# A change to a kernel

A Trainium2 kernel in raw Bass. Each change is traced through the code before it is run; then its result is given, and at the end why.

## The inputs

From the reference program:

~~~python
D_MODEL = 1024
BATCH = 1
SEQ = 128
DEPTH = 2
DEC_BATCH = 1
DEC_SEQ = 512
PAST_LEN = 128
GRID_W = 64
N_BRANCH = 3
BR_W = 512
HY_W = 512
HY_ORDER = 2
HY_SHORT = 3
HY_BANDS = 16
HY_POS_DIM = 1 + 2 * HY_BANDS
HY_FFN = 64
DA_HEADS = 4
DA_HEAD_DIM = 64
DA_V_DIM = 2 * DA_HEAD_DIM
MLA_HEADS = 8
MLA_NOPE = 64
MLA_ROPE = 32
MLA_V = 64
MLA_Q_LORA = 384
MLA_KV_LORA = 256
ROPE_BASE = 10000.0
Q_BLOCK = 128
ALPHA = (2 * DEPTH) ** 0.25
BETA = (8 * DEPTH) ** -0.25
LN_EPS = 1e-5
RMS_EPS = 1e-6
IN_SIZES = (3 * HY_W,
            2 * DA_HEADS * DA_HEAD_DIM,
            2 * DA_HEADS * DA_HEAD_DIM,
            DA_HEADS * DA_V_DIM,
            MLA_Q_LORA,
            MLA_KV_LORA,
            MLA_ROPE,
            N_BRANCH * BR_W,
            N_BRANCH * D_MODEL)
IN_SPLITS = tuple(int(v) for v in np.cumsum(IN_SIZES)[:-1])
D_IN = int(sum(IN_SIZES))
kernel_name = 'hybrid_hyena_diffattn_mla_dit_step'
~~~

The reference program's inputs, by name, type and shape:

~~~text
x_prompt: float32 [1, 128, 1024]
x_sample: float32 [1, 512, 1024]
c: float32 [1, 1024]
cache_diff_k: float32 [1, 2, 128, 2, 4, 64]
cache_diff_v: float32 [1, 2, 128, 4, 128]
cache_mla_ckv: float32 [1, 2, 128, 256]
cache_mla_krope: float32 [1, 2, 128, 32]
c_ctx: float32 [1024]
w_mod: float32 [2, 1024, 3072]
b_mod: float32 [2, 3072]
w_in: float32 [2, 1024, 8352]
hy_conv_w: float32 [2, 3, 1536]
hy_conv_b: float32 [2, 1536]
hy_ffn_w1: float32 [2, 33, 64]
hy_ffn_b1: float32 [2, 64]
hy_ffn_w2: float32 [2, 64, 64]
hy_ffn_b2: float32 [2, 64]
hy_ffn_w3: float32 [2, 64, 2048]
hy_sin_freq: float32 [2, 2, 64]
hy_log_decay: float32 [2, 2048]
hy_skip: float32 [2, 2, 512]
da_lambda: float32 [2, 4, 64]
da_subln: float32 [2, 128]
mla_q_norm: float32 [2, 384]
mla_w_uq: float32 [2, 384, 768]
mla_kv_norm: float32 [2, 256]
mla_w_ukv: float32 [2, 256, 1024]
w_branch: float32 [2, 3, 512, 1024]
w_out: float32 [2, 1024, 1024]
ln_g: float32 [2, 1024]
ln_b: float32 [2, 1024]
~~~

## The kernel

This version passes the check below. Parts that the changes do not touch are left out, as marked.

~~~python
import math
from contextlib import ExitStack
import numpy as np
import concourse.bass as bass
from concourse import mybir
DEPTH, D, LAT, CTX, PAST = 2, 1024, 512, 128, 128
NTOK = LAT + CTX
HALF = NTOK // 2
KD = D // 128
NT = NTOK // 128
HY, HY_FFN, POS = 512, 64, 33
CT = HY // 128
GRID_W = 64
DAH, DHD, DAV = 4, 64, 128
MH, MN, MR, MV = 8, 64, 32, 64
QL, KVL = 384, 256
NKEY = PAST + NTOK
LKEY = PAST + LAT
ALPHA = (2 * DEPTH) ** 0.25
LN_EPS, RMS_EPS = 1e-5, 1e-6
# ... lines 21 to 27 left out
MAGIC = 1.5 * 2 ** 23
# ... lines 29 to 34 stand in the diff
def vec(vecs, name):
# ... lines 36 to 38 left out
LAG = 2
def attention_steps(tag, heads, fillers, before=None, behind=None, full=False):
    steps, units, taken = [], [(h, t) for h in range(heads) for t in range(NT)], 0
# ... lines 42 to 51 left out
        upto = min(t, 3) + 1 + 4 * h if full else len(fillers) * (u + 1) // len(units)
# ... lines 53 to 57 left out
def path_steps(n):
# ... lines 59 to 70 stand in the diff
class ModSteps:
# ... lines 72 to 74 left out
        steps = []
# ... lines 76 to 82 left out
    def take(self, n):
        self.done += n
        return MODS[self.l][self.done - n:self.done]
def start_steps(ahead, inside):
    s = [("ht", c) for c in range(4)] + ahead + [("two", 0)]
    for c in range(4, KD):
        s += [("ht", c), ("two", c - 3)] + inside.get(c - 3, [])
    return s + [("two", kk) for kk in range(5, KD)]
def layer_steps(l):
    if l == 0:
        p = [("pmod", g) for g in range(4)]
        f = [("ffn", 0), ("ffn", 1)] + [("filt", t) for t in range(NT)] + [("fdft", i) for i in range(5)]
        rows = [("pmrow", g) for g in range(4)]
        s = [("lam", 0)] + f[:1] + rows[:1] + f[1:2] + rows[1:2] + p[:1] + rows[2:3] + p[1:2] + f[2:4] + rows[3:] + p[2:3]
        s += f[4:5] + p[3:] + start_steps([], {2: f[5:6], 4: f[6:7]})
# ... lines 98 to 104 stand in the diff
        convs = [("conv", 4 + 4 * o + c) for c in range(4)]
# ... lines 106 to 133 left out
    mods = ModSteps(l)
    for c, step in enumerate(path_steps(2)):
        s += [step] + ([("cload", 0)] if c == 0 else []) + mods.loads() + mods.take(MOD_PATH[l][c])
# ... lines 137 to 150 stand in the diff
    if kind in first:
# ... lines 152 to 158 stand in the diff
    TILE_AT.setdefault((l_, kind_, i_), g_)
NW = 3
NP = 5
SPLIT = [(kind, i) for kind, i in STEPS[0] if owned(kind, i)]
NSPLIT = len(SPLIT)
SPLIT_AT = {step: n for n, step in enumerate(SPLIT)}
# ... lines 165 to 170 left out
JOBS = {
# ... lines 172 to 218 left out
    "ml_score": lambda u: [("ml_exp", u + 1)],
# ... lines 220 to 227 stand in the diff
           fab_ready=10, odd_ready=6, spec_ready=12, ctx_spec=4, zt_ready=6, y_ready=2, z_ready=8, th_ready=36, gate_used=36,
# ... lines 229 to 235 stand in the diff
        rest = None
        for kind, i in STEPS[l]:
# ... lines 238 to 254 left out
def upto_table():
    table = {}
# ... lines 257 to 266 stand in the diff
    return table
UPTO = upto_table()
LOW_DVE = [[SPLIT_AT["conv", 4 + c] for c in range(5)], [SPLIT_AT["path", c] for c in range(4)] + [SPLIT_AT["qk", c] for c in range(2)]]
# ... lines 270 to 276 stand in the diff
# ... lines 277 to 296 left out
    negt = np.stack([-lin_lat[t] for t in tok] + [-lin_ctx], 1).astype(f)
# ... lines 298 to 306 left out
    lam = np.stack([[0.8 - 0.6 * math.exp(-0.3 * l), 0.2 + 0.6 * math.exp(-0.3 * l)] for l in range(DEPTH)])
# ... lines 308 to 313 left out
def build(nc, A, O):
# ... lines 315 to 317 left out
    AX = mybir.AxisListType.X
# ... lines 319 to 322 left out
    with ctx:
        at = [(nc.sbuf_base + 31) // 32 * 32]
        def sb(name, shape, dtype=f32, over=None):
            if over is None:
                over = at[0]
                at[0] += -(-int(np.prod(shape[1:])) * 4 // 32) * 32
                assert at[0] <= nc.sbuf_usable_end, name
            return nc.alloc_sbuf_tensor_at(name, shape, dtype, offset=over)
        Hh_at = at[0]
# ... lines 332 to 338 stand in the diff
        Wl = sb("Wl", [128, 2, KD, 128], f32r)
        cpad = sb("cpad", [128, KD, 32], over=Wl_at)
        MG = sb("MG", [128, KD * NTOK])
# ... lines 342 to 344 left out
        BR = sb("BR", [128, 2 * CT * NTOK], over=br_at)
# ... lines 346 to 348 left out
        ident, ones = fixed[:, 0:128], fixed[:, 128:256]
        rope_m = sb("rope_m", [128, 2, LAT])
        negt, hmask = fixed[:, 256:261], fixed[:, 261:266]
        ccol = sb("ccol", [128, KD, 2])
        csig = fixed[:, 266:282].rearrange("p (a b) -> p a b", b=2)
        modcs = sb("modc", [128, 2, 3 * KD, 2])
        fold = sb("fold", [128, KD, 2])
        bmods = fixed[:, 282:330].rearrange("p (a b) -> p a b", a=DEPTH)
# ... lines 357 to 361 left out
        fvec = vec(vecs, "hy_ffn")
# ... lines 363 to 375 stand in the diff
        WORK = 20640
        work = sb("work", [128, WORK])
        def area(base, off, *dims):
            n = int(np.prod(dims))
            ap = base[:, off:off + n]
            if len(dims) == 1:
                return ap
            names = "abcd"[:len(dims)]
            return ap.rearrange(f"p ({' '.join(names)}) -> p {' '.join(names)}",
                                **{c: d for c, d in zip(names, dims)})
        pmrow = area(work, 12816, 4, 128)
        ln_gc, ln_bc = vec(vecs, "ln_g"), vec(vecs, "ln_b")
        ZP = LAT + 2
# ... lines 389 to 395 stand in the diff
# ... lines 396 to 401 left out
        decay = area(work, 17936, 2, HY)
        oddb = area(work, 18960, 2, HY)
# ... lines 404 to 409 stand in the diff
        inv = area(MG, 2048, 2, 4, 128)
# ... lines 411 to 425 left out
        msd = raw[:, 0, 0:NTOK]
# ... lines 427 to 438 left out
# ... lines 439 to 445 stand in the diff
# ... lines 446 to 448 left out
        X = area(work, 0, NT, D)
        lng = area(work, 5120, D)
        lnb = area(work, 6144, D)
        MGh = sb("MGh", [128, KD, NTOK], f32r, over=work_at + 4 * 7168)
        MGl = sb("MGl", [128, KD, NTOK], f32r, over=work_at + 4 * 12288)
# ... lines 454 to 460 stand in the diff
        def sem(name):
            sems[name] = ctx.enter_context(nc.semaphore(name))
            return sems[name]
# ... lines 464 to 467 left out
        pmod_here = [sem(f"first_modulation_here{i}") for i in range(NP)]
        x_saved = sem("x_saved")
# ... lines 470 to 476 stand in the diff
        small_here = sem("small_here")
        filter_here = sem("filter_weights_and_decays_here")
# ... lines 479 to 484 left out
        ln_here = sem("ln_weights_here")
# ... lines 486 to 493 left out
        def after(name, l, count):
            return sems[name], l * PER[name] + count
# ... lines 496 to 498 left out
        def filled(l, kind, i, j=0):
            s, u, _ = SLOT[l, kind, i, j]
            return full[s], u + 1
        def full_of(l, kind, i, j=0):
            return full[SLOT[l, kind, i, j][0]]
        def freed(l, kind, i, j=0):
            before = SLOT[l, kind, i, j][2]
            return (sems[before[0]], before[1]) if before else (consts_here, 16 * N_CONSTS)
# ... lines 507 to 509 left out
        def slot(l, kind, i, j=0):
            return PS[SLOT[l, kind, i, j][0]]
        def halves(ap):
            return ap.rearrange("p (a b) -> p a b", a=2)
        def two(ps, n=HALF, p=128):
            return ps[0:p, :].rearrange("p (a b) -> p a b", a=2)[:, :, 0:n]
        block = ctx.enter_context(nc.Block())
        N_CONSTS, N_SMALL, N_FILTER, N_DA, N_ML = 2, 2, 2, 3, 4
        @block.sync
        def _(sp):
# ... lines 520 to 569 left out
            for l in range(DEPTH):
                for kind, i in STEPS[l]:
# ... lines 572 to 614 left out
# ... lines 615 to 628 stand in the diff
# ... lines 629 to 637 left out
        def _(pe):
# ... lines 639 to 658 left out
            def project_two(l, kk):
                pe.wait_ge(*after("h_lo", l, kk + 1))
                for i in range(2):
# ... lines 662 to 668 left out
                    if kk == 0:
                        pe.wait_ge(*after("w_lo", l, i + 1))
                    for out, t in outs:
# ... lines 672 to 687 stand in the diff
            def dft(l, kind, i, srcs, terms):
                pe.wait_ge(*freed(l, kind, i))
# ... lines 690 to 725 left out
            for l in range(DEPTH):
                for kind, i in STEPS[l]:
# ... lines 728 to 758 left out
                    elif kind in ("ffn", "nffn"):
# ... lines 760 to 762 left out
                        if i == 0:
                            pe.wait_ge(small_here, 16 * N_SMALL * (at_ + 1))
                            pe.wait_ge(feats_here, 16 * (at_ + 1))
# ... lines 766 to 774 stand in the diff
                        pe.wait_ge(*freed(l, kind, i))
# ... lines 776 to 961 left out
                    elif kind == "ml_pv":
                        if i == 0:
                            pe.wait_ge(*after("mv_ready", l, 3))
                        pe.wait_ge(*after("ml_pt", l, NT * (i + 1)))
# ... lines 966 to 976 stand in the diff
        def _(act):
            def link(ins):
                chain["act"] += 1
                ins.then_inc(act_chain, 1)
                act.wait_ge(act_chain, chain["act"])
            def copy(out, in_, scale=1.0):
                return act.activation(out, in_, ACT.Copy, scale=scale)
# ... lines 984 to 1000 left out
# ... lines 1001 to 1012 stand in the diff
                        split += 1
# ... lines 1014 to 1017 left out
                    elif kind == "mload":
# ... lines 1019 to 1021 left out
                        act.dma_start(modw[mod_buffer(l, i)], A["w_mod_rows"][len(MODS[0]) * l + i])\
                           .then_inc(mod_here[mod_buffer(l, i)], 16)
# ... lines 1024 to 1034 stand in the diff
                            act.wait_ge(*filled(l, kind, i))
# ... lines 1036 to 1049 left out
                    elif kind == "conv":
                        at_ = ("two", 0, i) if i < 2 else (kind, i)
                        act.wait_ge(*filled(l, *at_))
                        ps = slot(l, *at_)
# ... lines 1054 to 1060 stand in the diff
                        copy(r[:, 1:1 + HALF], ps[:, 0:HALF])
# ... lines 1062 to 1065 left out
                    elif kind == "taps":
# ... lines 1067 to 1073 stand in the diff
                            act.wait_ge(*after("decay_used", l, i))
                            act.activation(decay, expld[:, :, o, :], ACT.Exp, scale=negt[:, t:t + 1]).then_inc(sems["decay_ready"], 1)
# ... lines 1076 to 1165 left out
                    elif kind == "cc":
# ... lines 1167 to 1169 left out
                        for b in range(2):
                            last = copy(mkT[64:96, b, 0:PAST], ps[0:MR, 512:640])
# ... lines 1172 to 1178 stand in the diff
                        copy(stc[:, 0:KVL], ps[:, 0:KVL])
                        copy(stc[:, KVL:KVL + MR], ps[:, 512:512 + MR]).then_inc(sems["sc_ready"], 1)
# ... lines 1181 to 1223 left out
                        copy(Y[p:p + 64, i // 2, LAT:NTOK], ps[0:64, LAT:NTOK]).then_inc(sems["ml_o"], 1)
                    elif kind == "wo":
# ... lines 1226 to 1233 left out
                        copy_ = lambda o_, i_, s_: act.activation(o_, i_, ACT.Copy, scale=s_)
# ... lines 1235 to 1243 stand in the diff
                chain["dve"] += 1
                ins.then_inc(dve_chain, 1)
                dve.wait_ge(dve_chain, chain["dve"])
            signalled = {}
            def own(name):
                signalled[name] = signalled.get(name, 0) + 1
                return sems[name], signalled[name]
            TT, TS, STT = dve.tensor_tensor, dve.tensor_scalar, dve.scalar_tensor_tensor
# ... lines 1252 to 1254 left out
            def wide(v, n):
                return v.rearrange("p (m c) -> p m c", c=1).to_broadcast([128, n, 2])
# ... lines 1257 to 1259 left out
            def da_weights(l, u):
# ... lines 1261 to 1264 left out
                link(TS(e[:, 0, 0:n], e[:, 0, 0:n], s[:, 4:5], None, ALU.mult))
# ... lines 1266 to 1276 stand in the diff
                n, s, e = keysn(u), st[:, u % (LAG + 1)], Em[u % (LAG + 1)]
                dve.wait_ge(*after("ml_exp", l, u + 1))
# ... lines 1279 to 1284 stand in the diff
# ... lines 1285 to 1293 left out
            for l in range(DEPTH):
                for kind, i in STEPS[l]:
# ... lines 1296 to 1303 left out
                                .then_inc(sems["ss_ready"], 1)
                    elif kind in ("gmod", "nmod"):
# ... lines 1306 to 1318 left out
                        if (kind, i) == ("gmod", KD - 1):
                            gates = modcs[:, l % 2, 2 * KD:3 * KD, :]
                            TT(gates, gates, wide(bmods[:, l, 2 * KD:3 * KD], KD), ALU.add).then_inc(sems["g_ready"], 1)
                    elif kind == "lam":
# ... lines 1323 to 1340 stand in the diff
                        if i == 0:
                            dve.wait_ge(*after("ss_ready", l, 2 * KD))
# ... lines 1343 to 1363 left out
                    elif kind in ("ffn", "nffn"):
                        dve.wait_ge(*filled(l, kind, i))
                        ps = slot(l, kind, i)
# ... lines 1367 to 1374 stand in the diff
                            link(STT(a, k, -part, a, ALU.mult, ALU.add))
                        TS(a, a, math.pi - 1e-6, -(math.pi - 1e-6), ALU.min, ALU.max).then_inc(sems["farg_ready"], 1)
# ... lines 1377 to 1548 left out
                    elif kind == "dasq":
                        dve.wait_ge(*after("da_o", l, i + 1))
                        TT(sqd[:, i % 2], OT[:, i], OT[:, i], ALU.mult).then_inc(sems["da_sq"], 1)
# ... lines 1552 to 1560 stand in the diff
                        dve.reciprocal(msd, msd).then_inc(sems["da_rc"], 1)
                        dve.wait_ge(*own("da_rc"))
# ... lines 1563 to 1574 left out
                    elif kind == "kr":
# ... lines 1576 to 1586 left out
# ... lines 1587 to 1599 stand in the diff
# ... lines 1600 to 1614 left out
                    elif kind == "ml_score":
                        dve.wait_ge(*filled(l, kind, i))
                        softmax_max(slot(l, kind, i), keysn(i), st[:, i % (LAG + 1), 0:1]).then_inc(sems["ml_max"], 1)
                        dve.wait_ge(*own("ml_max"))
                        if i:
# ... lines 1620 to 1655 stand in the diff
                return pool.tensor_tensor(out, in_, high.bitcast(f32), ALU.subtract)
            def low_part(l, n):
                g = TILE_AT[(l, *SPLIT[n])]
# ... lines 1659 to 1664 stand in the diff
                minus(Wl[:, n % 2, 0:k, :], W[:, g % NW, 0:k, :], Wh[:, n % 2, 0:k, :])\
                    .then_inc(sems["w_lo"], 1)
            for l in range(DEPTH):
                split = 0
# ... lines 1669 to 1706 left out
def laid_out(x):
# ... lines 1708 to 1714 left out
    rows = lambda a: np.broadcast_to(a.reshape(DEPTH, 1, -1), (DEPTH, 128, a[0].size))
    first = np.pad(x["hy_ffn_w1"], ((0, 0), (0, HY_FFN - POS), (0, 0)))
    return {
        "fixed": np.concatenate([k["ident"], np.ones((128, 128), np.float32), k["negt"], k["hmask"],
# ... lines 1719 to 1725 stand in the diff
# ... lines 1726 to 1755 left out
~~~

## The check

Each version is built for the chip and then run in the instruction-level simulator with its race detector on. The run must end, and the outputs must be finite and agree with the reference within bounds. A version can fail by a data race, a semaphore race, a deadlock, NaN or inf, wrong values, a read of memory that it has not written, or a refusal by the build. The simulator fills memory that was never written with NaN and refuses most reads of bytes that still belong to an earlier tile.

## Change 1, to the kernel above

~~~diff
--- before.py
+++ after.py
@@ -29,6 +29,9 @@
 PI_HI, PI_MID = 6.28125, 0.0019350051879882812
 PI_LO = TWO_PI - PI_HI - PI_MID
 SLOTS = 4
+SPLIT_T = 384
+BLOCKS = {"xt": range(NT), "xta": range(3), "xtb": range(3, NT)}
+STATS = {3: (0, 0, 512), 6: (1, 512, 896), 7: (2, 896, 1024)}
 VECS = [("ln_g", KD), ("ln_b", KD), ("hy_conv_w", 36), ("hy_conv_b", 12), ("hy_skip", 8), ("hy_ffn", 4), ("da_subln", 1),
         ("mla_q_norm", 3), ("mla_kv_norm", 2)]
 NVEC = sum(n for _, n in VECS)
@@ -59,12 +62,12 @@
     return [("path", CT * n + c) for c in range(CT)]
 def merge_steps(n):
     return [(kind, KD * n + d) for d in range(KD) for kind in ("mgate", "mbranch")]
-MOD_PATH, MOD_MERGE, MOD_OUT = ((0, 1, 1, 1), (0, 0, 1, 1)), ((2, 1, 2, 1, 2, 1, 2, 1), (1,) * 6 + (0, 0)), ((0, 1, 2, 1, 2, 1, 2, 0), (0,) * 8)
+MOD_PATH, MOD_MERGE, MOD_OUT = ((0, 1, 1, 1), (0, 0, 1, 1)), ((2, 1, 2, 1, 2, 1, 2, 1), (1,) * 6 + (0, 0)), ((2, 2, 2, 1, 1, 1) + (0,) * 6, (0,) * 12)
 MODS = [[("gmod", g) for g in range(KD)] + [("nmod", g) for g in range(2 * KD if l < DEPTH - 1 else 0)] for l in range(DEPTH)]
 EARLY = [sum(MOD_PATH[l]) + sum(MOD_MERGE[l]) for l in range(DEPTH)]
 assert all(EARLY[l] + sum(MOD_OUT[l]) == len(MODS[l]) for l in range(DEPTH))
 def mod_buffer(l, m):
-    return 0 if l else m % 3 if m < EARLY[0] else 3 + (m - EARLY[0]) % 5
+    return 0 if l else m % 3 if m < EARLY[0] else (3, 4, 0, 5)[(m - EARLY[0]) % 4]
 def mod_user(l, m):
     users = [(a, n) for a in range(DEPTH) for n in range(len(MODS[a])) if mod_buffer(a, n) == mod_buffer(l, m)]
     return users.index((l, m)), users
@@ -98,7 +101,7 @@
         s += [("conv", 0), ("conv", 1), ("fdft", 0), ("fdft", 1), ("conv", 2), ("fdft", 2), ("conv", 3), ("fdft", 3), ("fdft", 4)]
     else:
         f = [("filt", t) for t in range(NT)]
-        s = [("lam", 0)] + start_steps([], {2: f[:1], 4: f[1:2]})
+        s = start_steps([("lam", 0)], {2: f[:1], 4: f[1:2]})
         s += f[2:3] + [("conv", 0), ("conv", 1)] + f[3:4] + [("conv", 2)] + f[4:] + [("conv", 3)]
         s += [("fdft", i) for i in range(5)]
     for o in range(2):
@@ -137,14 +140,19 @@
     for d in range(KD):
         gate, branch = merge_steps(2)[2 * d:2 * d + 2]
         s += [gate] + mods.loads() + [branch] + mods.take(MOD_MERGE[l][d])
-    for d in range(KD):
-        s += [("wo", d)]
-        if d:
-            s += [("xt", d - 1)]
-        s += mods.take(MOD_OUT[l][d])
-        if l < DEPTH - 1:
-            s += {3: [("nffn", 0)], 4: [("nsin", 0)], 5: [("nffn", 1)], 6: [("nsin", 1)]}.get(d, [])
-    return s + [("xt", KD - 1), ("ln", 0)]
+    last = l == DEPTH - 1
+    between = [[], [("xt", 0)], [("xt", 1)], [("xt", 2)], [("xt", 3)], [("xta", 4)], [("xta", 5)], [("xta", 6)],
+               [("xta", 7), ("lna", 0)], [("xtb", 4), ("lnx", 0)], [("xtb", 5), ("lnx", 1)], [("xtb", 6)]]
+    if not last:
+        between[7].append(("nhigh", 0))
+        between[8] = [("xta", 7), ("nhigh", 1), ("lna", 0)]
+        between[9] += [("nlam", 0), ("nexp", 0)]
+        between[10] += [("nexp", 1)]
+    for n, (step, behind) in enumerate(zip([("wo", d) for d in range(4)] + [(half, d) for half in ("woa", "wob") for d in range(4, KD)], between)):
+        s += [step] + behind + mods.take(MOD_OUT[l][n])
+        if not last:
+            s += {3: [("nffn", 0)], 4: [("nsin", 0)], 6: [("nffn", 1)], 7: [("nsin", 1)]}.get(n, [])
+    return s + [("xtb", 7), ("lnb", 0), ("lnx", 2), ("lnb", 1), ("lnx", 3), ("lnx", 4)] + [("nlow", 1)] * (not last)
 STEPS = [layer_steps(l) for l in range(DEPTH)]
 def owned(kind, i):
     first = {"conv": T_HY, "path": T_PATH, "mgate": T_MERGE, "qk": T_Q, "v": T_V, "dqkv": T_DQ, "kr": T_KR}
@@ -152,7 +160,7 @@
         return [("in", first[kind] + i)]
     if kind == "mbranch":
         return [("br", i)]
-    return [("out", i)] if kind == "wo" else []
+    return [("out", i)] if kind in ("wo", "woa") else []
 STREAM = [(l, kind, i, key) for l in range(DEPTH) for kind, i in STEPS[l] for key in owned(kind, i)]
 TILE_AT = {}
 for g_, (l_, kind_, i_, _) in enumerate(STREAM):
@@ -220,8 +228,18 @@
     "ml_ptrans": lambda u: [("ml_pt", u + 1)],
     "ml_pv": lambda h: [("ml_o", h + 1)],
     "wo": lambda d: [("r_ready", d + 1)],
+    "woa": lambda d: [("r_ready", d + 1)],
+    "wob": lambda d: [("r_ready", d + 5)],
     "xt": lambda d: [("x_part", d + 1)],
-    "ln": lambda d: [],
+    "xta": lambda d: [("x_part", d + 1)],
+    "xtb": lambda d: [("x_part", d + 5)],
+    "lna": lambda d: [],
+    "lnb": lambda d: [],
+    "lnx": lambda t: [],
+    "nlam": lambda i: [],
+    "nexp": lambda i: [],
+    "nhigh": lambda i: [],
+    "nlow": lambda i: [],
 }
 PER = dict(row_ready=4, px_ready=4, ln_scaled=5, ss_ready=2 * KD, g_ready=KD + 1, h_f32=4, h_act=4, h_hi=8, h_lo=8, br_f32=12, br_hi=12, mg_hi=8, mg_ready=8,
            w_hi=NSPLIT, w_lo=NSPLIT, up_ready=12, tap_ready=12, conv_ready=12, farg_ready=2, hid_ready=2, decay_ready=10, decay_used=10,
@@ -229,7 +247,7 @@
            raw_ready=12, qk_ready=8, kc_ready=1, sk_ready=1, v_ready=4, da_max=40, da_exp=40, da_p=20, da_pt=20,
            da_o=4, da_sq=4, da_ms=4, da_rt=1, da_rc=1, da_n=4, c_raw=5, c_sq=5, kr_raw=1, cc_ready=2, kr_ready=1, m_ms=2, m_rt=1, m_rc=1,
            pad_ready=1, lam_sum=1, lam_exp=1, c_ready=2, sc_ready=1, mv_ready=3, mqr_raw=2, mqn_ready=8, mq_ready=8, mk_ready=8, ml_max=40, ml_exp=40, ml_p=40,
-           ml_pt=40, ml_o=8, r_ready=8, x_part=8, ln_var=1, ln_rt=1, x_ready=5)
+           ml_pt=40, ml_o=8, r_ready=12, x_part=12, ln_var=2, ln_rt=2, ln_shift=1, x_ready=5)
 def slot_table():
     table, at, uses, last = {}, 0, [0] * SLOTS, [None] * SLOTS
     for l in range(DEPTH):
@@ -257,10 +275,13 @@
     for l in range(DEPTH):
         steps = [(n, step) for n, step in enumerate(STEPS[l]) if step[0] not in ("gmod", "nmod", "cload", "mload")]
         places = [n for n, (_, step) in enumerate(steps) if step in SPLIT_AT]
-        table[l, STEPS[l].index(("ht" if l == 0 else "lam", 0))] = 2
+        table[l, STEPS[l].index(("ht", 0))] = 2
         for n, (a, b) in list(enumerate(zip(places, places[1:])))[1:]:
             near = b - a <= 2 or (SPLIT[n][0] == "conv" and b - a <= 3) or SPLIT[n] == ("qk", 0)
-            table[l, steps[a if near else a + 1][0]] = n + 2
+            if n + 2 < NSPLIT and SPLIT[n + 2][0] == "woa":
+                table[l, steps[places[n - 1] + 1][0]] = n + 2
+            else:
+                table[l, steps[a if near else a + 1][0]] = n + 2
         table[l, STEPS[l].index(("inv", 4))] = SPLIT_AT["qk", 2] + 1
         early = SPLIT_AT["conv", 8]
         table[l, STEPS[l].index(("conv", 6))] = early + 1
@@ -270,7 +291,7 @@
 LOW_BETWEEN = {("inv", 2): SPLIT_AT["conv", 9], ("conv", 9): SPLIT_AT["conv", 10], ("conv", 10): SPLIT_AT["conv", 11]}
 LOWS = LOW_DVE[0] + list(LOW_BETWEEN.values()) + LOW_DVE[1]
 def low_by_vector(l, n):
-    return n in LOWS or (l == 0 and n in (0, 1))
+    return n in LOWS or n in (0, 1)
 def constants():
     f = np.float32
     pos_row = np.repeat(np.arange(LAT // GRID_W), GRID_W).astype(f)
@@ -332,7 +353,9 @@
         Hh = sb("Hh", [128, KD, NTOK], f32r)
         Hl = sb("Hl", [128, KD, NTOK], f32r)
         pmod_w = sb("pmod_w", [128, NP, 2, KD, 128], over=Hh_at)
-        late_w = sb("late_modulation_w", [128, 5, D], over=Hh_at + 4 * 5120)
+        Oh = sb("Oh", [128, 4, KD, 128], f32r, over=Hh_at)
+        Ol = sb("Ol", [128, 4, KD, 128], f32r, over=Hh_at + 4 * 4096)
+        late_w = sb("late_modulation_w", [128, 2, D], over=Hh_at + 4 * 8192)
         W = sb("W", [128, NW, KD, 128])
         Wh = sb("Wh", [128, 2, KD, 128], f32r)
         Wl_at = at[0]
@@ -363,13 +386,11 @@
         subln = vec(vecs, "da_subln")
         qn = vec(vecs, "mla_q_norm")
         kvn = vec(vecs, "mla_kv_norm")
-        fw = sb("fw", [HY_FFN, 2, 2 * HY_FFN])
-        fw1, fw2 = fw[0:POS, 0, :], fw[:, 1, :]
+        fw = sb("fw", [128, 2, HY_FFN])
         lp = small[:, NVEC:NVEC + 4 * DHD].rearrange("p (a b) -> p a b", a=4)
         lpj = sb("lpj", [128, 2, DHD])
         lamc = small[:, NVEC + 4 * DHD:NVEC + 4 * DHD + 8]
         st = sb("st", [128, LAG + 1, 8])
-        lnst = sb("lnst", [128, NT, 2, 6])
         lnmv = sb("lnmv", [128, NT, 2])
         lnr = sb("lnr", [128, NT])
         work_at = at[0]
@@ -389,7 +410,7 @@
         V4 = area(work, 0, CT, 642)
         G4 = area(work, 2568, CT, 642)
         feats = area(work, 5136, NTOK)[0:POS]
-        rr = area(work, 5776, 2, NTOK)
+        rr = area(work, 5776, 2, HALF)
         zT = area(work, 5136, NT, HY)
         tB, tC = area(work, 5136, 1024), area(work, 6160, 1024)
         PM = area(work, 7696, 2, 2, 1024)
@@ -404,6 +425,7 @@
         fwdc = area(BR, 4736, 2, 128)
         invc = area(MG, 4800, 2, 128)
         w3 = area(BR, 0, 2, HY)
+        lnst, lnsh = area(BR, 4992, NT, 3, 6), area(BR, 5088, 1)
         expld = area(BR, 2048, 2, 2, HY)
         hid = area(BR, 4096, NTOK)
         fwd = area(MG, 0, 5, 2, 128)
@@ -439,7 +461,7 @@
         wuq = area(work, 18176, 3, 768)
         sqm = area(work, 0, 3, NTOK)
         stc = area(work, 1920, KVL + MR)
-        msm = area(work, 12672, NTOK)
+        msm = area(work, 12672, HALF)
         cc = area(work, 17216, KVL)
         ckr = area(work, 17472, MR)
         krs = raw[0:MR, 0, 0:NTOK]
@@ -454,7 +476,7 @@
         rT = raw
         crow, csg = area(BR, 1024, D)[0:2], th[:].rearrange("p a b -> p (a b)")[0:2, 0:D]
         cb = area(work, 18432, 2, D)
-        modw = [area(work, off, D) for off in (17408, 5120, 6144)] + [late_w[:, n, :] for n in range(5)]
+        modw = [area(work, off, D) for off in (17408, 5120, 6144)] + [late_w[:, n, :] for n in range(2)] + [area(MG, 3072, D)]
         mod_early, mod_late = raw[:].rearrange("p a b -> p (a b)")[:, 0:D], area(BR, 1024, D)
         PS = [ctx.enter_context(nc.psum_tensor(f"PS{i}", [128, 1024], f32)) for i in range(SLOTS)]
         sems = {}
@@ -470,7 +492,7 @@
         c_rows = sem("c_rows_ready")
         c_saved = sem("c_rows_saved")
         c_here = sem("c_rows_here")
-        mod_here = [sem(f"modulation_weights_here{i}") for i in range(8)]
+        mod_here = [sem(f"modulation_weights_here{i}") for i in range(6)]
         consts_here = sem("consts_here")
         rope_here = sem("rope_here")
         x_here = sem("x_here")
@@ -615,14 +637,14 @@
                     if (kind, i) == ("conv", 2) and l == 0:
                         layer_tables(0, 3)
                         sp.dma_start(rope_m[:], A["rope_m"]).then_inc(rope_here, 16)
-                    if kind == "wo" and i >= 2 and l < DEPTH - 1:
+                    if kind in ("wo", "woa") and i >= 2 and l < DEPTH - 1:
                         if i == 2:
                             sp.wait_ge(*after("mg_ready", l, KD))
                             sp.wait_ge(*filled(l, "mbranch", 3 * KD - 1))
                             sp.wait_ge(*mod_done(l, EARLY[l] - 1))
                         for part in ((0,), (), (1, 2), (3,), (), ())[i - 2]:
                             layer_tables(l + 1, part)
-                        upto = (0, 0, 3, 5, 6, 7, 8, 9)
+                        upto = (0, 0, 4, 4, 6, 8, 9, 9)
                         for n in range(EARLY[l] + upto[i - 1], EARLY[l] + upto[i]):
                             at_, users = mod_user(l, n)
                             if at_:
@@ -672,16 +694,31 @@
                         last = pe.matmul(out, Wl[:, i, kk, :], Hh[:, kk, t], start=False, stop=kk == KD - 1)
                     if kk == KD - 1:
                         last.then_inc(full_of(l, "two", 0, i), 1)
+            def project_half(l, kind, d):
+                n = SPLIT_AT["woa", d]
+                ps = slot(l, kind, d)
+                t, width = (slice(0, SPLIT_T), SPLIT_T) if kind == "woa" else (slice(SPLIT_T, NTOK), NTOK - SPLIT_T)
+                pe.wait_ge(*after("w_hi", l, n + 1))
+                pe.wait_ge(*freed(l, kind, d))
+                for kk in range(KD):
+                    pe.matmul(ps[:, 0:width], Oh[:, d - 4, kk, :], MGh[:, kk, t], start=kk == 0, stop=False)
+                    pe.matmul(ps[:, 0:width], Oh[:, d - 4, kk, :], MGl[:, kk, t], start=False, stop=False)
+                pe.wait_ge(*after("w_lo", l, n + 1))
+                for kk in range(KD):
+                    last = pe.matmul(ps[:, 0:width], Ol[:, d - 4, kk, :], MGh[:, kk, t], start=False, stop=kk == KD - 1)
+                last.then_inc(full_of(l, kind, d), 1)
             def sums(ps, i, squares):
-                for a in range(2):
-                    for k, sq in enumerate(squares):
-                        last = pe.matmul(ps[32 * i:32 * i + 32, 512 * a:512 * a + HALF], ones[:, 0:32],
+                for k, sq in enumerate(squares):
+                    for a in range(2):
+                        r = 64 * (i % 2) + 32 * a
+                        last = pe.matmul(ps[r:r + 32, 0:HALF], ones[:, 0:32],
                                          sq[:, HALF * a:HALF * a + HALF], start=k == 0, stop=k == len(squares) - 1)
                 return last
             def spread(ps, i, rows):
                 for a in range(2):
-                    last = pe.matmul(ps[:, 512 * a:512 * a + HALF], ones[32 * i:32 * i + 1, :],
-                                     rows[32 * i:32 * i + 1, HALF * a:HALF * a + HALF], start=True, stop=True)
+                    r, c = 64 * (i % 2) + 32 * a, HALF * (i // 2)
+                    last = pe.matmul(ps[:, 512 * a:512 * a + HALF], ones[r:r + 1, :], rows[r:r + 1, c:c + HALF],
+                                     start=True, stop=True)
                 return last
             def transpose(out, in_, p=128):
                 return pe.transpose(out, in_, ident[0:p, 0:p])
@@ -766,9 +803,11 @@
                         else:
                             pe.wait_ge(*after("hid_ready", at_, 1))
                         for a in range(2):
-                            last = pe.matmul(ps[:, 512 * a:512 * a + HALF],
-                                             fw2 if i else fw1,
-                                             (hid[0:HY_FFN] if i else feats)[:, HALF * a:HALF * a + HALF], start=True, stop=True)
+                            r = slice(HY_FFN * a, HY_FFN * a + HY_FFN)
+                            if i == 0:
+                                last = pe.matmul(ps[r, 0:HALF], fw[0:POS, 0, :], feats[:, HALF * a:HALF * a + HALF], start=True, stop=True)
+                            else:
+                                last = pe.matmul(ps[r, 0:HALF], fw[r, 1, :], hid[r, 0:HALF], start=True, stop=True)
                         last.then_inc(full_of(l, kind, i), 1)
                     elif kind == "filt":
                         o, t = divmod(i, NT)
@@ -966,11 +1005,13 @@
                         values(l, kind, i, Vm, MV * i, MV, PTm, PTmc[:, i % 2])
                     elif kind == "wo":
                         project(l, kind, i, MGh, MGl, KD)
-                    elif kind == "xt":
-                        pe.wait_ge(*freed(l, kind, i))
-                        ps = slot(l, kind, i)
-                        pe.wait_ge(*after("r_ready", l, i + 1))
-                        for t in range(NT):
+                    elif kind in ("woa", "wob"):
+                        project_half(l, kind, i)
+                    elif kind in ("xt", "xta", "xtb"):
+                        pe.wait_ge(*freed(l, kind, i))
+                        ps = slot(l, kind, i)
+                        pe.wait_ge(*after("r_ready", l, i + 5 if kind == "xtb" else i + 1))
+                        for t in BLOCKS[kind]:
                             last = transpose(ps[:, 128 * t:128 * t + 128], rT[:, i % 2, 128 * t:128 * t + 128])
                         last.then_inc(full_of(l, kind, i), 1)
         @block.scalar
@@ -1001,12 +1042,15 @@
             def high_part(l, n):
                 g = TILE_AT[(l, *SPLIT[n])]
                 act.wait_ge(w_here[g % NW], 16 * (g // NW + 1))
+                if SPLIT[n][0] == "woa":
+                    copy(Oh[:, SPLIT[n][1] - 4], W[:, g % NW]).then_inc(sems["w_hi"], 1)
+                    return
                 if l or n >= 2:
                     act.wait_ge(*tile_done(l, n - 2))
                 k = CT if SPLIT[n][0] == "mbranch" else KD
                 copy(Wh[:, n % 2, 0:k, :], W[:, g % NW, 0:k, :]).then_inc(sems["w_hi"], 1)
             for l in range(DEPTH):
-                split = 0
+                split = 2 if l else 0
                 for place, (kind, i) in enumerate(STEPS[l]):
                     while split < UPTO.get((l, place), 0):
                         high_part(l, split)
@@ -1024,11 +1068,21 @@
                     elif kind == "pmrow":
                         act.wait_ge(*filled(l, kind, i))
                         copy(pmrow[:, i], slot(l, kind, i)[:, 0:128]).then_inc(sems["row_ready"], 1)
-                    elif kind == "lam":
+                    elif kind == "lam" and l == 0:
                         act.wait_ge(*after("lam_sum", l, 1))
                         act.activation(lamc[:, 4:6], lamc[:, 4:6], ACT.Exp).then_inc(sems["lam_exp"], 1)
-                        act.wait_ge(filter_here, 16 * N_FILTER * (l + 1))
+                        act.wait_ge(filter_here, 16 * N_FILTER)
                         link(act.activation(expld, expld, ACT.Exp))
+                        act.activation(decay, expld[:, :, 0, :], ACT.Exp, scale=negt[:, 0:1]).then_inc(sems["decay_ready"], 1)
+                    elif kind == "nhigh":
+                        high_part(l + 1, i)
+                    elif (kind, i) == ("nexp", 0):
+                        act.wait_ge(filter_here, 16 * N_FILTER * (l + 2))
+                        link(act.activation(expld, expld, ACT.Exp))
+                    elif (kind, i) == ("nexp", 1):
+                        act.wait_ge(*after("lam_sum", l + 1, 1))
+                        act.activation(lamc[:, 4:6], lamc[:, 4:6], ACT.Exp).then_inc(sems["lam_exp"], 1)
+                        act.wait_ge(*after("ss_ready", l + 1, 2 * KD))
                         act.activation(decay, expld[:, :, 0, :], ACT.Exp, scale=negt[:, 0:1]).then_inc(sems["decay_ready"], 1)
                     elif kind == "ht":
                         if i % 2:
@@ -1054,7 +1108,7 @@
                         if i >= 2:
                             act.wait_ge(*after("conv_ready", l, i - 1))
                         elif l:
-                            act.wait_ge(*after("x_part", l - 1, 8))
+                            act.wait_ge(*after("x_part", l - 1, 12))
                         if i < 2:
                             act.wait_ge(*after("pad_ready", l, 1))
                         r = raw[:, i % 2, :]
@@ -1067,7 +1121,14 @@
                         middle_tap(l, i)
                     elif kind in ("ffn", "nsin"):
                         act.wait_ge(*after("farg_ready", l + (kind == "nsin"), i + 1))
-                        act.activation(hid, rr[:, 0], ACT.Sin).then_inc(sems["hid_ready"], 1)
+                        if i == 0:
+                            act.activation(hid[:, 0:HALF], rr[:, 0], ACT.Sin).then_inc(sems["hid_ready"], 1)
+                            continue
+                        for d in range(2):
+                            for a in range(2):
+                                last = act.activation(hid[HY_FFN * d:HY_FFN * d + HY_FFN, HALF * a:HALF * a + HALF],
+                                                      rr[HY_FFN * a:HY_FFN * a + HY_FFN, 0], ACT.Sin)
+                        last.then_inc(sems["hid_ready"], 1)
                     elif kind == "filt":
                         o, t = divmod(i, NT)
                         if i:
@@ -1172,7 +1233,7 @@
                         last.then_inc(sems["cc_ready"], 1)
                     elif kind == "mrt":
                         act.wait_ge(*after("m_ms", l, 2))
-                        act.activation(msm[0:64], msm[0:64], ACT.Sqrt).then_inc(sems["m_rt"], 1)
+                        act.activation(msm, msm, ACT.Sqrt).then_inc(sems["m_rt"], 1)
                     elif kind == "sc":
                         act.wait_ge(*filled(l, kind, i))
                         ps = slot(l, kind, i)
@@ -1235,9 +1296,27 @@
                         copy_(r[:, 0:HALF], ps[:, 0:HALF], g[:, 0:1])
                         copy_(r[:, HALF:LAT], ps[:, 512:512 + LAT - HALF], g[:, 0:1])
                         copy_(r[:, LAT:NTOK], ps[:, 512 + LAT - HALF:512 + HALF], g[:, 1:2]).then_inc(sems["r_ready"], 1)
-                    elif kind == "ln":
-                        act.wait_ge(*after("ln_var", l, 1))
-                        act.activation(lnr[:], lnr[:], ACT.Sqrt).then_inc(sems["ln_rt"], 1)
+                    elif kind == "woa":
+                        act.wait_ge(*filled(l, kind, i))
+                        act.wait_ge(*after("x_part", l, i - 1))
+                        act.activation(rT[:, i % 2, 0:SPLIT_T], slot(l, kind, i)[:, 0:SPLIT_T], ACT.Copy,
+                                       scale=modcs[:, l % 2, 2 * KD + i, 0:1]).then_inc(sems["r_ready"], 1)
+                    elif kind == "wob":
+                        act.wait_ge(*filled(l, kind, i))
+                        act.wait_ge(*after("x_part", l, i + 3))
+                        ps, r, g = slot(l, kind, i), rT[:, i % 2, :], modcs[:, l % 2, 2 * KD + i, :]
+                        act.activation(r[:, SPLIT_T:LAT], ps[:, 0:LAT - SPLIT_T], ACT.Copy, scale=g[:, 0:1])
+                        act.activation(r[:, LAT:NTOK], ps[:, LAT - SPLIT_T:NTOK - SPLIT_T], ACT.Copy, scale=g[:, 1:2])\
+                           .then_inc(sems["r_ready"], 1)
+                    elif kind == "lna" or (kind, i) == ("lnb", 0):
+                        n = 1 if kind == "lna" else 2
+                        r = lnr[:, 0:3] if kind == "lna" else lnr[:, 3:NT]
+                        act.wait_ge(*after("ln_var", l, n))
+                        act.activation(r, r, ACT.Sqrt).then_inc(sems["ln_rt"], 1)
+                    elif (kind, i) == ("lnx", 4) and l < DEPTH - 1:
+                        act.wait_ge(*after("ln_shift", l, 1))
+                        act.activation(X[:, 4, :], X[:, 4, :], ACT.Identity, scale=lnr[:, 4:5], bias=lnsh)\
+                           .then_inc(sems["x_ready"], 1)
         @block.vector
         def _(dve):
             def link(ins):
@@ -1266,11 +1345,11 @@
                 STT(e[:, 0, 0:n], e[:, 1, 0:n], s[:, 6:7], e[:, 0, 0:n], ALU.mult, ALU.add).then_inc(sems["da_p"], 1)
                 dve.wait_ge(*own("da_p"))
             def low_part(l, n):
-                if n > 1 and not low_by_vector(l, n - 1):
+                if (n > 1 and not low_by_vector(l, n - 1)) or (l and n == 0):
                     dve.wait_ge(*after("w_lo", l, n))
                 g = TILE_AT[(l, *SPLIT[n])]
                 dve.wait_ge(*after("w_hi", l, n + 1))
-                if n > 1:
+                if l or n > 1:
                     dve.wait_ge(*tile_done(l, n - 2))
                 TT(Wl[:, n % 2], W[:, g % NW], Wh[:, n % 2].bitcast(f32), ALU.subtract).then_inc(sems["w_lo"], 1)
             def ml_weights(l, u):
@@ -1279,6 +1358,19 @@
                 link(dve.reciprocal(s[:, 4:5], s[:, 2:3]))
                 TS(e[:, 0:n], e[:, 0:n], s[:, 4:5], None, ALU.mult).then_inc(sems["ml_p"], 1)
                 dve.wait_ge(*own("ml_p"))
+            def lam_values(l):
+                if l:
+                    dve.wait_ge(*after("ss_ready", l, 2 * KD))
+                    shift, scale = modcs[:, l % 2, 0:KD, :], modcs[:, l % 2, KD:2 * KD, :]
+                    both = modcs[:, l % 2, 0:2 * KD, :]
+                    link(TT(both, both, wide(bmods[:, l, 0:2 * KD], 2 * KD), ALU.add))
+                    link(TT(fold[:], scale, wide(ln_bc, KD), ALU.mult))
+                    link(TT(shift, shift, fold[:], ALU.add))
+                    link(TT(scale, scale, wide(ln_gc, KD), ALU.mult))
+                link(TT(lpj[:], lp[:, 0:4:2, :], lp[:, 1:4:2, :], ALU.mult))
+                link(dve.tensor_reduce(lamc[:, 2:4], lpj[:], AX, ALU.add))
+                TS(lamc[:, 4:6], lamc[:, 2:4], 1.0, None, ALU.mult).then_inc(sems["lam_sum"], 1)
+                dve.wait_ge(*own("lam_sum"))
             dve.wait_ge(consts_here, 16 * N_CONSTS)
             dve.wait_ge(c_sig, 1)
             link(dve.memset(cpad[:], 0.0))
@@ -1323,18 +1415,8 @@
                         dve.wait_ge(small_here, 16 * N_SMALL * (l + 1))
                         clear_pads().then_inc(sems["pad_ready"], 1)
                         dve.wait_ge(*own("pad_ready"))
-                        if l:
-                            dve.wait_ge(*after("ss_ready", l, 2 * KD))
-                            shift, scale = modcs[:, l % 2, 0:KD, :], modcs[:, l % 2, KD:2 * KD, :]
-                            both = modcs[:, l % 2, 0:2 * KD, :]
-                            link(TT(both, both, wide(bmods[:, l, 0:2 * KD], 2 * KD), ALU.add))
-                            link(TT(fold[:], scale, wide(ln_bc, KD), ALU.mult))
-                            link(TT(shift, shift, fold[:], ALU.add))
-                            link(TT(scale, scale, wide(ln_gc, KD), ALU.mult))
-                        link(TT(lpj[:], lp[:, 0:4:2, :], lp[:, 1:4:2, :], ALU.mult))
-                        link(dve.tensor_reduce(lamc[:, 2:4], lpj[:], AX, ALU.add))
-                        TS(lamc[:, 4:6], lamc[:, 2:4], 1.0, None, ALU.mult).then_inc(sems["lam_sum"], 1)
-                        dve.wait_ge(*own("lam_sum"))
+                        if l == 0:
+                            lam_values(0)
                     elif kind == "ht":
                         ps = slot(l, kind, i)
                         s, b = modcs[:, l % 2, KD + i, :], modcs[:, l % 2, i, :]
@@ -1367,8 +1449,7 @@
                         a, k = rr[:, 0], rr[:, 1]
                         if i:
                             dve.wait_ge(*after("hid_ready", l + (kind == "nffn"), 1))
-                        link(TS(halves(a), two(ps), fvec[:, i:i + 1], fvec[:, 2 + i:3 + i],
-                                ALU.add, ALU.mult))
+                        link(TS(a, ps[:, 0:HALF], fvec[:, i:i + 1], fvec[:, 2 + i:3 + i], ALU.add, ALU.mult))
                         link(TS(k, a, 1 / TWO_PI, MAGIC, ALU.mult, ALU.add))
                         link(TS(k, k, MAGIC, None, ALU.subtract))
                         for part in (PI_HI, PI_MID, PI_LO):
@@ -1552,9 +1633,9 @@
                         dve.wait_ge(*own("da_sq"))
                     elif kind == "dams":
                         dve.wait_ge(*filled(l, kind, i))
-                        rows = slice(32 * i, 32 * i + 32)
-                        TS(halves(msd[rows]), slot(l, kind, i)[rows].rearrange("p (a b) -> p a b", a=2)[:, :, 0:HALF],
-                           1.0 / DAV, RMS_EPS, ALU.mult, ALU.add).then_inc(sems["da_ms"], 1)
+                        rows, c = slice(64 * (i % 2), 64 * (i % 2) + 64), HALF * (i // 2)
+                        TS(msd[rows, c:c + HALF], slot(l, kind, i)[rows, 0:HALF], 1.0 / DAV, RMS_EPS, ALU.mult, ALU.add)\
+                            .then_inc(sems["da_ms"], 1)
                         dve.wait_ge(*own("da_ms"))
                     elif kind == "dart":
                         dve.wait_ge(*after("da_rt", l, 1))
@@ -1587,13 +1668,13 @@
                         dve.wait_ge(*own("kr_ready"))
                     elif kind == "mms":
                         dve.wait_ge(*filled(l, kind, i))
-                        rows = slice(32 * i, 32 * i + 32)
-                        TS(halves(msm[rows]), slot(l, kind, i)[rows].rearrange("p (a b) -> p a b", a=2)[:, :, 0:HALF],
-                           1.0 / (KVL if i else QL), RMS_EPS, ALU.mult, ALU.add).then_inc(sems["m_ms"], 1)
+                        rows = slice(64 * i, 64 * i + 64)
+                        TS(msm[rows], slot(l, kind, i)[rows, 0:HALF], 1.0 / (KVL if i else QL), RMS_EPS, ALU.mult, ALU.add)\
+                            .then_inc(sems["m_ms"], 1)
                         dve.wait_ge(*own("m_ms"))
                     elif kind == "mrt":
                         dve.wait_ge(*after("m_rt", l, 1))
-                        dve.reciprocal(msm[0:64], msm[0:64]).then_inc(sems["m_rc"], 1)
+                        dve.reciprocal(msm, msm).then_inc(sems["m_rc"], 1)
                         dve.wait_ge(*own("m_rc"))
                     elif kind == "mb":
                         dve.wait_ge(*filled(l, kind, i))
@@ -1620,36 +1701,55 @@
                             ml_weights(l, i - 1)
                     elif kind == "ml_ptrans" and i == MH * NT - 1:
                         ml_weights(l, i)
-                    elif kind == "xt":
+                    elif kind in ("xt", "xta", "xtb"):
                         dve.wait_ge(*filled(l, kind, i))
-                        ps = slot(l, kind, i)
-                        x = X[:, :, 128 * i:128 * i + 128]
+                        ps, blocks = slot(l, kind, i), BLOCKS[kind]
+                        t0, t1 = blocks[0], blocks[-1] + 1
+                        x = X[:, t0:t1, 128 * i:128 * i + 128]
                         if i == 0:
                             dve.wait_ge(x_here, 32 * (l + 2))
-                        STT(x, x, ALPHA, ps[:, 0:640].rearrange("p (a b) -> p a b", a=NT), ALU.mult, ALU.add).then_inc(sems["x_part"], 1)
+                        STT(x, x, ALPHA, ps[:, 128 * t0:128 * t1].rearrange("p (a b) -> p a b", a=t1 - t0), ALU.mult, ALU.add)\
+                            .then_inc(sems["x_part"], 1)
                         dve.wait_ge(*own("x_part"))
-                        if i % 4 == 3:
-                            for t in range(NT):
-                                last = dve.bn_stats(lnst[:, t, i // 4, :], X[:, t, 512 * (i // 4):512 * (i // 4) + 512])
+                        if i in STATS:
+                            part, c0, c1 = STATS[i]
+                            for t in blocks:
+                                last = dve.bn_stats(lnst[:, t, part, :], X[:, t, c0:c1])
                             link(last)
-                    elif kind == "ln":
-                        for t in range(NT):
+                    elif kind == "lna" or (kind, i) == ("lnb", 0):
+                        t0, t1 = (0, 3) if kind == "lna" else (3, NT)
+                        for t in range(t0, t1):
                             last = dve.bn_aggr(lnmv[:, t, :], lnst[:, t, :, :].rearrange("p a b -> p (a b)"))
                         link(last)
-                        TS(lnr[:], lnmv[:, :, 1], LN_EPS, None, ALU.add).then_inc(sems["ln_var"], 1)
+                        TS(lnr[:, t0:t1], lnmv[:, t0:t1, 1], LN_EPS, None, ALU.add).then_inc(sems["ln_var"], 1)
                         dve.wait_ge(*own("ln_var"))
-                        dve.wait_ge(*after("ln_rt", l, 1))
-                        link(dve.reciprocal(lnr[:], lnr[:]))
+                        if kind == "lna" and l < DEPTH - 1:
+                            low_part(l + 1, 0)
+                        if kind == "lna":
+                            dve.wait_ge(*after("ln_rt", l, 1))
+                            link(dve.reciprocal(lnr[:, 0:3], lnr[:, 0:3]))
+                            if l == DEPTH - 1:
+                                dve.wait_ge(ln_here, 32 * DEPTH)
+                    elif kind == "lnb":
+                        dve.wait_ge(*after("ln_rt", l, 2))
+                        link(dve.reciprocal(lnr[:, 3:NT], lnr[:, 3:NT]))
+                        if l < DEPTH - 1:
+                            STT(lnsh, lnmv[:, 4, 0:1], -1.0, lnr[:, 4:5], ALU.mult, ALU.mult).then_inc(sems["ln_shift"], 1)
+                            dve.wait_ge(*own("ln_shift"))
+                    elif kind == "lnx":
+                        x = X[:, i, :]
                         if l == DEPTH - 1:
-                            dve.wait_ge(ln_here, 32 * DEPTH)
-                        for t in range(NT):
-                            x = X[:, t, :]
-                            if l == DEPTH - 1:
-                                link(STT(x, x, lnmv[:, t, 0:1], lng, ALU.subtract, ALU.mult))
-                                STT(x, x, lnr[:, t:t + 1], lnb, ALU.mult, ALU.add).then_inc(sems["x_ready"], 1)
-                            else:
-                                TS(x, x, lnmv[:, t, 0:1], lnr[:, t:t + 1], ALU.subtract, ALU.mult).then_inc(sems["x_ready"], 1)
-                            dve.wait_ge(*own("x_ready"))
+                            link(STT(x, x, lnmv[:, i, 0:1], lng, ALU.subtract, ALU.mult))
+                            STT(x, x, lnr[:, i:i + 1], lnb, ALU.mult, ALU.add).then_inc(sems["x_ready"], 1)
+                            dve.wait_ge(*after("x_ready", l, i + 1))
+                        elif i < 4:
+                            TS(x, x, lnmv[:, i, 0:1], lnr[:, i:i + 1], ALU.subtract, ALU.mult).then_inc(sems["x_ready"], 1)
+                            dve.wait_ge(*after("x_ready", l, i + 1))
+                    elif kind == "nlow":
+                        low_part(l + 1, i)
+                    elif kind == "nlam":
+                        dve.wait_ge(small_here, 16 * N_SMALL * (l + 2))
+                        lam_values(l + 1)
         @block.gpsimd
         def _(pool):
             def minus(out, in_, high):
@@ -1659,6 +1759,10 @@
                 if low_by_vector(l, n - 1):
                     pool.wait_ge(*after("w_lo", l, n))
                 pool.wait_ge(*after("w_hi", l, n + 1))
+                if SPLIT[n][0] == "woa":
+                    d = SPLIT[n][1] - 4
+                    minus(Ol[:, d], W[:, g % NW], Oh[:, d]).then_inc(sems["w_lo"], 1)
+                    return
                 if l or n >= 2:
                     pool.wait_ge(*tile_done(l, n - 2))
                 k = CT if SPLIT[n][0] == "mbranch" else KD
@@ -1719,7 +1823,7 @@
                                  flat(np.stack([x["c"][0], x["c_ctx"]], -1).reshape(KD, 128, 2).transpose(1, 0, 2)),
                                  flat(columns(x["b_mod"]).transpose(1, 0, 2))], 1),
         "small": np.concatenate(vecs + [rows(x["da_lambda"]), rows(k["lam_init"])], -1),
-        "fw": np.stack([np.concatenate([w, w], -1) for w in (first, x["hy_ffn_w2"])], 2),
+        "fw": np.stack([np.concatenate([w, w], 1) for w in (first, x["hy_ffn_w2"])], 2),
         "w3": x["hy_ffn_w3"].reshape(DEPTH, HY_FFN, 2, 2 * HY).transpose(0, 2, 1, 3).reshape(DEPTH, 128, 2 * HY),
         "w_mod": tiles(x["w_mod"][0:1, :, 0:2 * D]),
         "w_mod_rows": np.concatenate([x["w_mod"][0, :, 2 * D:], x["w_mod"][1, :, 0:2 * D], x["w_mod"][1, :, 2 * D:]], -1)
~~~

### Trace

1. The hunks in order:
 - Constants: `SPLIT_T`, `BLOCKS`, `STATS`.
 - `MOD_OUT` and `mod_buffer`: 9 late modulation tiles over buffers 3, 4, 0, 5.
 - `layer_steps`, `owned`, `JOBS`, `PER`: `woa`/`wob`, `xta`/`xtb`, `lna`/`lnb`/`lnx`, `nhigh`/`nlow`/`nlam`/`nexp`.
 - `upto_table` and `low_by_vector`: places for high parts; tiles 0 and 1 go to the vector engine in both layers.
 - Buffers: `Oh`, `Ol` and a smaller `late_w` over `Hh`/`Hl`; `fw`, `rr`, `msm` smaller; `lnst`, `lnsh` in `BR`; `modw[5]` in `MG`.
 - SP: `upto`.
 - PE: `project_half`, `sums`, `spread`, the ffn halves, the transposes.
 - ACT: `high_part`, next-layer steps, split evacuation, one layer-norm block.
 - DVE: `lam_values`, row sums, split norm.
 - Pool: low parts of `woa`. Host: layout of `fw`.

2. Do the modulation counts hold? `EARLY[0]` is 3 + 12 = 15, `MOD_OUT[0]` sums to 2+2+2+1+1+1 = 9, and 24 tiles are listed. Layer 1 has 2 + 6 = 8 and 0 late. Late loads use buffers 3,4,0,5,3,4,0,5,3. SP loads 0..3 at `wo` 2, 4..5 at `woa` 4, 6..7 at `woa` 5 and 8 at `woa` 6. Tiles 0 and 1 are used after `wo` 0, while their printed waits (`mg_ready`, the last `mbranch`, `mod_done` of early tile 14) all come before `wo` 0. The reloads wait on the previous user of the buffer. No cycle shows in the printed lines.

3. Do the overlays collide? `Oh` covers words 0..4095 of the `Hh`/`Hl` region, `Ol` 4096..8191, `late_w` 8192..10239; the region is 2·5120 = 10240. The first `Oh` write (tile `woa` 4) is placed at the step after `wo` 2, once ACT has seen `wo` 2 filled; PE completes matmuls in program order, so every `mgate` read of `Hh` is over. `modw[5]` takes `MG` 3072..4095, between `inv` (ending at 3072) and `invc` (4800). `lnst` takes `BR` 4992..5081 and `lnsh` 5088; `fwdc` ends at 4992 and `BR` has 5120. These close.

4. `rr` with `HALF` columns, and ffn. Layer 1 of the filter network writes `ps[r, 0:HALF]` with r = 0..63 and 64..127, in different quadrants of one bank. The PSUM page says clears go by bank and quadrant, so neither start clears the other. `hid[:, 0:HALF]` holds both token halves on two partition groups; for i == 1 the four Sin calls fill `hid` on both groups and all 640 columns. `fw` becomes `[128, 2, 64]` per layer: 64 rows repeated on axis 1, then stacked on axis 2. This matches.

5. `sums` writes row r = 64·(i%2) + 32a, columns 0..319. For `dams`, i = 0..3 fills rows 0..63 or 64..127 and columns `HALF*(i//2)`, so `msd` is complete. `spread` reads r and c by the same formula. For `mms`, i = 0 and 1 fill all 128 rows of `msm`, which is what Sqrt and `reciprocal` now read. Closed.

6. Split projection. `woa` writes 384 columns, `wob` 256, each in one bank. ACT for `woa` i waits `x_part` i−1, the release of `rT[i%2]` by block i−2. `wob` 4 waits 7, which is `xta` 6; `wob` 6 waits 9, which is `xtb` 4. `r_ready` runs 1..8 for `wo` and `woa`, 9..12 for `wob`; `xtb` waits i+5. `PER` is 12 for both. Copies into `rT` 384..511 read `ps` 0..127, and 512..639 read 128..255. `xtb` puts t = 3, 4 at columns 384..639, each transpose inside one bank. `STATS` covers 0..512, 512..896, 896..1024. Closed.

7. High and low parts. The `nhigh` tiles are done on ACT, and layer 1 starts with `split = 2`. Both engines increment `w_lo`. DVE's `low_part(1, 0)` first meets `(l and n == 0)` and waits `after("w_lo", 1, 0)`, that is all NSPLIT low parts of layer 0; tile 1 follows on DVE itself, and Pool waits when `low_by_vector(l, n - 1)`. So every shared increment of `w_lo` here is ordered. `tile_done` with a negative index lies in left-out lines; nothing rests on it.

8. `nlam` and `nexp`. `lam_values(1)` waits `small_here` and `ss_ready` 16; the decay in `nexp` 1 waits `ss_ready` 16 before writing work 17936..18959, which overlaps `modw[0]` (17408..18431) and `cb`. The last `nmod` precedes that count. Closed as far as printed.

9. The norm tail of layer 0. Steps: `lnb` 0, `lnx` 2, `lnb` 1, `lnx` 3, `lnx` 4, after `lnx` 0 and 1. DVE increments `x_ready` for i = 0..3: `TS(x, x, ...).then_inc(sems["x_ready"], 1)` followed by `dve.wait_ge(*after("x_ready", l, i + 1))`. ACT increments the same semaphore for block 4: `act.activation(X[:, 4, :], ...).then_inc(sems["x_ready"], 1)`. What orders the two?

10. ACT's only new wait there is `after("ln_shift", l, 1)`. DVE signals `ln_shift` in `lnb` 1, before it issues `lnx` 3. Values: after `lnx` 0, 1, 2, each waited for on DVE, the semaphore is 3. `ln_shift` then becomes 1. From here DVE runs `TS` on `X[:, 3, :]` (adds 1, then waits for 4) and ACT runs the activation on `X[:, 4, :]` (adds 1). Neither waits on the other. If ACT finishes first, the value is 4 while `X[:, 3]` is still being written, and DVE's wait for 4 passes on ACT's increment.

11. Does some other line order it? The architecture page of the Trainium skill says engines run in parallel and synchronize only through semaphores. The sole wait on DVE in ACT's `lnx` 4 step is `ln_shift`, which precedes both increments. DVE has no wait on ACT between `lnb` 1 and `lnx` 3. The order is therefore free, and the wait `x_ready >= 4` can be met by either of two unordered increments. In layer 1 the case vanishes: `l == DEPTH - 1` keeps all five blocks on DVE.

12. Is there damage to data? The tiles are disjoint (`X[:, 3]` and `X[:, 4]`), so the accesses do not overlap. A consumer waiting for 5 sees both; one waiting for 4 could read `X[:, 3]` early, but those PE lines are left out. The ambiguity of the wait itself needs no consumer. Contrast step 7, where mixed increments are each preceded by a wait.

13. Weighing. Counts, overlays and the split projection close. The fault met is in the layer 0 tail: `x_ready` has increments from DVE and ACT that nothing orders, with a DVE wait for 4 between them. It exists on every schedule as an unordered pair, whichever engine wins. The forecast is a semaphore race at that wait.

Verdict before the run: it fails with a semaphore race (chance of passing: 12 in 100).

### Result

The version failed with a semaphore race.

~~~text
SemaphoreRace: DVE (I-16539) waits for semaphore $174 x_ready >= 4, which can be met by DVE (I-16536) (incremented it to 4) and also by Activation (I-13513) (incremented it to 5): on hardware the wait may pass after either.
~~~

## Trying a fix

Steps 9 and 10 found it: DVE I-16539 is the wait for 4 behind `lnx` 3, I-16536 that block's increment, and Activation I-13513 block 4's increment to 5. ACT must wait for 4 before its activation, which orders its increment after all four counted ones.

~~~diff
--- before.py
+++ after.py
@@ -1316,4 +1316,5 @@
                     elif (kind, i) == ("lnx", 4) and l < DEPTH - 1:
                         act.wait_ge(*after("ln_shift", l, 1))
+                        act.wait_ge(*after("x_ready", l, 4))
                         act.activation(X[:, 4, :], X[:, 4, :], ACT.Identity, scale=lnr[:, 4:5], bias=lnsh)\
                            .then_inc(sems["x_ready"], 1)
~~~

ACT increments `x_ready` only after DVE's four increments, so the DVE wait for 4 cannot be met by it. No cycle arises: up to `lnx` 3, DVE needs only ACT's earlier `ln_rt`. No count or buffer changes. The remaining risk is a second fault hidden behind this one, in the next layer's early tiles, in `tile_done` with negative indices, or in left-out consumers of the split projection. Chance of passing: 77 in 100.

The patched version passed the check.

The run confirms that the added wait orders ACT's increment and that the build and simulation complete; the patched version was not run on a chip. The patch cures the fault and gives up the overlap of block 4's activation with block 3's `TS`. The forecast's "DVE needs only ACT's earlier `ln_rt`" is false: `low_part(l + 1, 0)` also waits for ACT's `w_hi`, which likewise comes earlier in ACT's order.

## Why change 1 failed

For a wait for at least a count on a semaphore whose increments are all of 1, as here, an increment that it did not count must be ordered after the wait or after the increments that it did count. Block 4's increment on ACT was ordered after neither: `ln_shift`, its only tie to DVE there, comes before block 3's increment and the wait for 4. Before the change, DVE made all the layer-norm increments of `x_ready`, each followed by its own wait.

On a chip the wait could pass before block 3 has landed. Whether a later DVE instruction then reads `X[:, 3, :]` too early is not settled by the printed lines.

The trace in hindsight. Steps 9 to 11 decided it, and the message confirms them.

Step 2 is loosely worded, though its conclusion holds, where it says that the printed waits "all come before `wo` 0". The quoted SP waits stand inside `if i == 2:` under `kind in ("wo", "woa")`, so SP executes them at its step `wo` 2; it is the events waited for that precede `wo` 0.

Steps 7 and 8 rested partly on left-out lines, as did step 12 on readers of `X`. The failing run may not have exercised the overlays to the end, but the patched version keeps the same overlays and passed the check.

To carry over. When part of a loop that signals a shared semaphore moves to another engine, check each `wait_ge` on that semaphore: where all its increments are of 1, every increment that the wait does not count must be ordered after the wait or after the increments that it counts.
